# A change to a kernel

A Trainium2 kernel in raw Bass. Each change is traced through the code before it is run; then its result is given, and at the end why.

## The inputs

From the reference program:

~~~python
D_MODEL = 2048
BATCH = 1
SEQ = 256
DEPTH = 1
GRID_W = 64
CTX_LEN = 256
RWKV_HEADS = 16
RWKV_HEAD_DIM = 64
RWKV_WIDTH = RWKV_HEADS * RWKV_HEAD_DIM
DECAY_LORA = 96
ICL_LORA = 96
GATE_LORA = 64
RWKV_GN_EPS = 64e-5
GLA_HEADS = 4
GLA_KEY_DIM = 128
GLA_VAL_DIM = 256
GLA_QK_WIDTH = GLA_HEADS * GLA_KEY_DIM
GLA_V_WIDTH = GLA_HEADS * GLA_VAL_DIM
GLA_GATE_LORA = 16
GLA_TAU = 16.0
GLA_CHUNK = 64
GLA_NORM_EPS = 1e-5
D_FF_RAW = -(-8 * D_MODEL // 3)
D_FF = -(-D_FF_RAW // 256) * 256
NORM_EPS = 1e-6
RWKV_SPLITS = (RWKV_WIDTH, RWKV_WIDTH, RWKV_WIDTH, DECAY_LORA, DECAY_LORA, ICL_LORA, ICL_LORA, GATE_LORA)
GLA_SPLITS = (GLA_QK_WIDTH, GLA_QK_WIDTH, GLA_V_WIDTH, GLA_V_WIDTH, GLA_GATE_LORA, GLA_GATE_LORA)
RWKV_IN = sum(RWKV_SPLITS)
MIX_IN = RWKV_IN + sum(GLA_SPLITS)
N_IN = MIX_IN + 2 * D_MODEL
kernel_name = 'hybrid_rwkv7_gla_gated_dit_block'
~~~

The reference program's inputs, by name, type and shape:

~~~text
x: float32 [1, 256, 2048]
c: float32 [1, 2048]
ctx: float32 [1, 256, 2048]
c_ctx: float32 [2048]
ada_w: float32 [1, 2048, 12288]
ada_b: float32 [1, 12288]
norm_pre_mix: float32 [1, 2048]
norm_post_mix: float32 [1, 2048]
norm_pre_ffn: float32 [1, 2048]
norm_post_ffn: float32 [1, 2048]
w_in: float32 [1, 2048, 10720]
shift_mu: float32 [1, 3520]
rwkv_w0: float32 [1, 2, 1024]
rwkv_w2: float32 [1, 2, 96, 1024]
rwkv_a0: float32 [1, 2, 1024]
rwkv_a2: float32 [1, 2, 96, 1024]
rwkv_g2: float32 [1, 64, 1024]
rwkv_k_k: float32 [1, 1024]
rwkv_k_a: float32 [1, 1024]
rwkv_r_k: float32 [1, 16, 64]
rwkv_ln_g: float32 [1, 1024]
rwkv_ln_b: float32 [1, 1024]
w_rwkv_up: float32 [1, 1024, 2048]
gla_alpha_up: float32 [1, 2, 16, 512]
gla_alpha_b: float32 [1, 2, 512]
gla_norm_g: float32 [1, 1024]
w_gla_up: float32 [1, 1024, 2048]
w_out: float32 [1, 2048, 2048]
ffn_w_gate: float32 [1, 2048, 5632]
ffn_w_up: float32 [1, 2048, 5632]
ffn_w_down: float32 [1, 5632, 2048]
~~~

## The kernel

This version passes the check below. Parts that the changes do not touch are left out, as marked.

~~~python
import math
from contextlib import ExitStack
import concourse.bass as bass
from concourse import mybir
D = 2048
SEQ = 256
CTX = 256
GRID_W = 64
GRID_H = SEQ // GRID_W
RH, RD = 16, 64
RW = RH * RD
LORA = 96
GLORA = 64
GH, GK, GV = 4, 128, 256
GQW, GVW = GH * GK, GH * GV
GLR = 16
FF = 5632
P = 128
KT = D // P
TOK = CTX + SEQ
RWKV_IN = 3 * RW + 4 * LORA + GLORA
MIX_IN = RWKV_IN + 2 * GQW + 2 * GVW + 2 * GLR
PAIRS = RW // P
C = 64
NCH = TOK // C
NORM_EPS = 1e-6
# ... lines 27 to 47 left out
N_PX = 86
LORA_COLS = [3 * RW + LORA * n for n in range(5)]
LORA_TILES = [[(3 * RW + P * n, P)] for n in range(3)]
LORA_TILES += [[(3 * RW + 3 * P, RWKV_IN - 3 * RW - 3 * P), (RWKV_IN + 2 * GQW + 2 * GVW, 2 * GLR)]]
LORA_WIDE = [sum(w for _, w in tile) for tile in LORA_TILES]
def lora_rows(px, at, n):
    return px.rearrange("f p t -> (f p) t")[T_LORA * P + at:T_LORA * P + at + n, :]
RAW = 4
TILE = 2048
KH = 8
LATE = 2 * KT
LATE_N = 6 * KT - LATE
LATE_CW = 2048
LATE_FOLDS = LATE_N * P // LATE_CW
def b32(ap):
    return ap.bitcast(f32)
def hybrid_block(nc, A, out):
# ... lines 65 to 68 left out
    def sem(name):
        live.append(nc.alloc_semaphore(name=name))
        return live[-1]
# ... lines 72 to 86 left out
    px = dram("px_scratch", (N_PX, P, TOK))
# ... lines 88 to 93 left out
    def alloc(stack, name, shape, dt=f32):
        return stack.enter_context(nc.sbuf_tensor(name, shape, dt))
    def psum(stack, name, cols):
        cols = -(-cols // 512) * 512
        return stack.enter_context(nc.psum_tensor(name, [P, cols], f32))
    with top:
        ident = alloc(top, "ident", [P, P])
        ones = alloc(top, "ones", [P, P])
        head_ones = alloc(top, "head_ones", [P, P])
        prm = alloc(top, "prm", [P, PROWS * P])
        modv = alloc(top, "modv", [P, 6 * KT, 2])
# ... lines 105 to 108 left out
        def col(name, n=0, w=1):
            return prm[:, COL[name] + n:COL[name] + n + w]
        class Raw:
            def __init__(self, tag, slots):
                self.slots = slots
                self.landed = [nc.alloc_semaphore(name=f"{tag}_w_landed{n}") for n in range(RAW)]
# ... lines 115 to 134 left out
            def load(self, eng, src, m, t, shape):
                s = m % self.R
                if self.prefetched and isinstance(t, int) and t < self.R:
                    return
                if not (isinstance(t, int) and t < self.R):
                    lo = self.lo_odd if m % 2 else self.lo_even
                    eng.wait_ge(lo, halves(t, 1 - self.R // 2))
                w = shape[0] * shape[1]
                eng.dma_start(self.raw[:, s, 0:w].rearrange("p (k n) -> p k n", k=shape[0]), src)\
                   .then_inc(self.landed[s], 16)
            def load_beside(self, eng, sources, m, t):
                s, wide = m % self.R, sum(n for _, n in sources)
                eng.wait_ge(self.lo_odd if m % 2 else self.lo_even, halves(t, 1 - self.R // 2))
                at = 0
                for src, n in sources:
                    eng.dma_start(self.raw[:, s, 0:KT * wide].rearrange("p (k n) -> p k n", k=KT)[:, :, at:at + n], src)\
                       .then_inc(self.landed[s], 16)
                    at += n
# ... lines 153 to 157 left out
            def split_hi(self, act, m, t, w=TILE, extra=0):
                s = m % self.R
                act.wait_ge(self.landed[s], landings(t, self.landed_before + 16 * extra))
                if not (isinstance(t, int) and t < self.S):
                    act.wait_ge(self.used, t - self.S + 1)
                act.activation(self.hi[:, m % self.S, 0:w], self.raw[:, s, 0:w], ACT.Copy)\
                   .then_inc(self.hi_done, 1)
            def split_lo(self, eng, m, t, w=TILE):
                s = m % self.R
                eng.wait_ge(self.hi_done, t + 1)
                eng.tensor_tensor(self.lo[:, m % self.S, 0:w], self.raw[:, s, 0:w],
                                  b32(self.hi[:, m % self.S, 0:w]), ALU.subtract)\
                   .then_inc(self.lo_odd if m % 2 else self.lo_even, 1)
            def wait_split(self, pe, m, t):
                pe.wait_ge(self.lo_odd if m % 2 else self.lo_even, halves(t, 1))
        class Tile:
            def __init__(self, i, per, const):
                self.i, self.per, self.const = i, per, const
# ... lines 176 to 196 left out
        def mm3(pe, o, wh, wl, xh, xl, first, last):
            pe.matmul(o, wh, xh, start=first, stop=False)
            pe.matmul(o, wh, xl, start=False, stop=False)
            return pe.matmul(o, wl, xh, start=False, stop=last)
        def mm_wide(pe, o, wh, wl, x, k, first, last):
            both, hi = o.rearrange("p (a t) -> p a t", a=2), o[:, 0:SEQ]
# ... lines 203 to 207 left out
        ph_hx, ph_h = ExitStack(), ExitStack()
        tail_at = -(-nc.sbuf_base // 32) * 32
        with ph_hx:
# ... lines 211 to 220 stand in the diff
                raw.close()
                end_phase()
# ... lines 223 to 229 left out
def phase_inputs(nc, A, env):
    alloc, psum, sem, col = (env[k] for k in ("alloc", "psum", "sem", "col"))
    ident, ones, head_ones, prm, modv = (env[k] for k in ("ident", "ones", "head_ones", "prm", "modv"))
    h_hi, h_lo = env["h_hi"], env["h_lo"]
    one_minus_mu, half_mu, one_minus_ka = env["one_minus_mu"], env["half_mu"], env["one_minus_ka"]
    raw, siluc = env["raw"], env["siluc"]
# ... lines 236 to 251 left out
        q, at = COL[name], 0
# ... lines 253 to 256 left out
    s_const = sem("i_constants_made")
    s_prow = sem("i_param_rows_landed")
    s_prmT = sem("i_params_transposed")
    s_prm = sem("i_params_ready")
# ... lines 261 to 272 stand in the diff
    s_rowc = sem("i_ada_row_copied")
# ... lines 274 to 277 left out
    s_hh = sem("i_h_hi_ready")
    s_hl, s_hlo = sem("i_h_lo_even_ready"), sem("i_h_lo_odd_ready")
    ada = A["ada_w"].rearrange("a (k p) n -> p (a k) n", p=P)
    CW = 512
    PANELS = LATE * P // CW
    TILES = 4 * PANELS
    def panel(p):
        return p // 2 + PANELS // 2 * (p % 2)
    with ExitStack() as st:
        prow = alloc(st, "prow", [P, PROWS, P])
        xt = alloc(st, "xt", [P, 2, D])
        fm = alloc(st, "fm", [P, KT, TOK])
# ... lines 290 to 305 stand in the diff
            eng.tensor_tensor(h_lo[:, k, :], hbuf[:, k % 2, :], b32(h_hi[:, k, :]), ALU.subtract)\
               .then_inc(done_sem, 1)
        tokens = [(xt[:, 0], A["ctx"][0, 0:P, :]), (xt[:, 1], A["ctx"][0, P:2 * P, :]),
                  (x_rows[:, 0], A["x"][0, 0:P, :]), (x_rows[:, 1], A["x"][0, P:2 * P, :])]
        with nc.Block() as block:
# ... lines 311 to 333 left out
            def _(sp):
                for n, (to, src) in enumerate(tokens):
                    sp.dma_start(to, src).then_inc(s_xt[n], 16)
                for t in range(TILES):
                    if t >= RAW:
                        sp.wait_ge(s_used, t - RAW + 1)
# ... lines 340 to 345 stand in the diff
                    sp.dma_start(raw.slots[:, n].rearrange("p (k n) -> p k n", k=shape[0]), src)\
                      .then_inc(raw.landed[n], 16)
# ... lines 348 to 368 stand in the diff
                    for f in range(4):
# ... lines 370 to 381 stand in the diff
                for t in range(TILES):
                    p, q = t // 4, t % 4
                    pe.wait_ge(raw.landed[t % RAW], 16 * (t // RAW + 1))
                    for g in range(4):
# ... lines 386 to 430 stand in the diff
                dve.tensor_tensor(siluc[:].rearrange("p v k -> p (v k)"), c, sigc[:], ALU.mult)
# ... lines 432 to 438 stand in the diff
                dve.tensor_scalar(half_mu[:], mu, 0.5, None, ALU.mult)
                dve.tensor_scalar(one_minus_ka[:], col("rwkv_k_a", 0, PAIRS), -1.0, 1.0, ALU.mult, ALU.add)
                def row(p):
                    dve.wait_ge(s_used, 4 * p + 4)
                    if p >= 2:
                        dve.wait_ge(s_modp, p - 1)
                    dve.tensor_copy(rows[:, p % 2, :], p_row[p % 2][:]).then_inc(s_rowc, 1)
                def mod(p):
                    at = 4 * panel(p)
                    dve.wait_ge(s_modp, p + 1)
# ... lines 449 to 458 stand in the diff
                    dve.scalar_tensor_tensor(out=gain[:, at, :], in0=modv[:, KT + 4 * j:KT + 4 * j + 4, :], scalar=1.0,
# ... lines 460 to 466 stand in the diff
                        for v, lo in ((1, 0), (0, CTX)):
                            last = dve.tensor_scalar(hbuf[:, k % 2, lo:lo + CTX], fm[:, k, lo:lo + CTX],
                                                     gain[:, k, v:v + 1], modv[:, k, v:v + 1], ALU.mult, ALU.add)
# ... lines 470 to 488 stand in the diff
                    mod(2 * j + 1)
                    group(j)
# ... lines 491 to 497 left out
def phase_w_in(nc, A, env):
    alloc, psum, sem, Ring = (env[k] for k in ("alloc", "psum", "sem", "Ring"))
    h_hi, h_lo, px = env["h_hi"], env["h_lo"], env["px"]
# ... lines 501 to 517 stand in the diff
            for seg in W_IN_SEGMENTS:
                n = seg[1] // 2
# ... lines 520 to 523 left out
        def start(i, before):
            return isinstance(i, int) and i + before == 0
# ... lines 526 to 535 left out
        with nc.Block() as block:
            @block.sync
            def _(sp):
                def body(seg, i, before, prev):
                    for m in range(4):
# ... lines 541 to 544 left out
                        elif m < 3 and prev:
                            late.load(sp, prev[0], prev[1], 2 * m + 2, 2 * m + 4)
# ... lines 547 to 564 stand in the diff
                                  .rearrange("f p t -> p f t"), stage[:, g, :, toks(seg)]).then_inc(s_out[g], 16)
                def body(seg, i, before, prev):
                    for m in range(4):
                        ring.split_hi(act, m, tile_no(i, 4, m + 4 * before))
                        if m == 1 and not (isinstance(i, int) and i == 0):
# ... lines 570 to 583 stand in the diff
            def _(pool):
                def body(seg, i, before, prev):
# ... lines 586 to 603 stand in the diff
                            dve.wait_ge(s_evac, i * 2 + (2 * b + g))
                        dve.tensor_copy(low[:], both[:, :, SEQ:]).then_inc(s_low, 1)
                        dve.wait_ge(s_low, i * 2 + (2 * (wide_before(before) - back) + g + 1))
                        dve.tensor_tensor(stage[:, g, :, CTX:], both[:, :, 0:SEQ], low[:], ALU.add).then_inc(s_evac, 1)
                    else:
                        dve.tensor_copy(stage[:, g], both).then_inc(s_evac, 1)
                def body(seg, i, before, prev):
                    ring.split_lo(dve, 0, tile_no(i, 4, 4 * before))
                    if not (isinstance(i, int) and i == 0):
                        copy(seg, i, before, 1, 1)
# ... lines 614 to 648 stand in the diff
                def body(seg, i, before, prev):
                    ts = slice(0, TOK)
                    for g in range(2):
                        if not start(i, before):
                            pe.wait_ge(s_evac, i * 2 + (2 * before + g - 1))
                        for q in range(2):
                            m = 2 * g + q
                            ring.wait_split(pe, m, tile_no(i, 4, m + 4 * before))
                            s = m % ring.S
                            for f in range(2):
                                o = pp[g][:, f * TOK:(f + 1) * TOK]
                                for k in range(KH):
                                    at = slice(k * 256 + f * P, k * 256 + (f + 1) * P)
                                    kk = KH * q + k
                                    if seg[2]:
                                        last = mm_wide(pe, o, ring.hi[:, s, at], ring.lo[:, s, at], h_x, kk, kk == 0,
                                                       kk == KT - 1)
                                        continue
# ... lines 667 to 689 stand in the diff
        alloc, sem = env["alloc"], env["sem"]
        self.w = A["ada_w"].rearrange("a (k p) n -> p (a k) n", p=P)
        self.c, self.acc = env["siluc"], env["late_acc"]
        self.raw = env["hx"][:].rearrange("p (a k) t -> p a (k t)", a=2)
        self.landed = [sem(f"late_ada_landed{n}") for n in range(2)]
        self.used = sem("late_ada_used")
        self.base, n = {}, 0
        for key, seg in enumerate(W_IN_SEGMENTS):
            self.base[key] = n
            n += len(LATE_STEPS[key]) * (seg[1] // 2)
    def steps(self, seg, i, lo, hi, back=0):
# ... lines 701 to 709 left out
    def load(self, eng, seg, i, lo, hi, back=0):
        for i, c, t, kk, cg in self.steps(seg, i, lo, hi, back):
            if not (isinstance(i, int) and t < 2):
                eng.wait_ge(self.used, i * c + (t - 1))
            at = LATE * P + cg * LATE_CW
            eng.dma_start(self.raw[:, t % 2], self.w[:, bass.ds(kk, 1), at:at + LATE_CW]
                          .rearrange("p k n -> p (k n)")).then_inc(self.landed[t % 2], 16)
    def accumulate(self, dve, seg, i, lo, hi):
        for i, c, t, kk, cg in self.steps(seg, i, lo, hi):
# ... lines 719 to 731 left out
    def __init__(self, stack, env, A):
        nc, alloc = env["nc"], env["alloc"]
        self.w = A["w_in"].rearrange("a (k p) n -> p (a k) n", p=P)
        self.hx, self.px, self.live = env["hx"], env["px"], env["live"]
        self.raw = alloc(stack, "gate_w", [P, 2, TILE])
        self.stage = alloc(stack, "gate_stage", [P, self.STAGES, SEQ])
        self.landed = [nc.alloc_semaphore(name=f"gate_w_landed{n}") for n in range(2)]
        self.used = nc.alloc_semaphore(name="gate_w_used")
        self.copied = nc.alloc_semaphore(name="gate_copied")
        self.stored = [nc.alloc_semaphore(name=f"gate_stored{n}") for n in range(self.STAGES)]
    def begin(self, first, tiles, banks):
        self.first, self.tiles, self.banks = first, tiles, banks
# ... lines 744 to 746 left out
    def load(self, eng, t):
        t += self.first
        if t >= 2:
            eng.wait_ge(self.used, t - 1)
        at = MIX_IN + P * t
        eng.dma_start(self.raw[:, t % 2].rearrange("p (k n) -> p k n", k=KT), self.w[:, :, at:at + P])\
           .then_inc(self.landed[t % 2], 16)
# ... lines 754 to 766 left out
        at = self.first + t
# ... lines 768 to 773 left out
        at = self.first + t
# ... lines 775 to 781 left out
    alloc, psum, sem, col, px = (env[k] for k in ("alloc", "psum", "sem", "col", "px"))
# ... lines 783 to 795 left out
    s_kx, s_sq, s_ss, s_mx, s_nrm = (sem(f"r_{n}") for n in
                                     ("k_scaled", "k_squared", "k_square_sums", "norm_floored", "norm_ready"))
# ... lines 798 to 836 left out
        gates = env["gates"].begin(GLA_GATES, 2 * KT - GLA_GATES - Gates.SCAN,
                      [psum(st, f"r_pg{n}", 512) for n in range(2)])
# ... lines 839 to 851 left out
                def load(j):
                    if j >= 2:
                        sp.wait_ge(s_mk, j - 1)
                        sp.wait_ge(s_nk, j - 1)
                        sp.wait_ge(s_nr, j - 1)
                    for n, t in enumerate((T_K, T_V)):
                        sp.dma_start(pad[:, j % 2, n, :, 1:SEQ + 1], px[t + j].rearrange("p (s t) -> p s t", s=2))\
                          .then_inc(s_in[j % 2], 16)
                    sp.dma_start(rpad[:, j % 2, 1:SEQ + 1], px[T_R + j, :, CTX:]).then_inc(s_in[j % 2], 16)
# ... lines 861 to 1069 left out
    alloc, psum, sem = (env[k] for k in ("alloc", "psum", "sem"))
# ... lines 1071 to 1099 left out
        xt = pair_of("xt", [U8, C])
# ... lines 1101 to 1105 left out
        S = pair_of("S", [U8, C])
# ... lines 1107 to 1112 left out
        gates = env["gates"].begin(2 * KT - Gates.SCAN, Gates.SCAN, [pb[1][:, 0:BANK]])
# ... lines 1114 to 1246 left out
                def turn(c, d, l, src):
                    dve.transpose(turned[d][:], src).then_inc(sm("turned", d), 1)
                    dve.wait_ge(sm("turned", d), c * GROW + (l + 1))
                    dve.tensor_tensor(quads(step[d][:]), quads(turned[d][:]), mask(LEVEL + l, d), ALU.mult)\
                       .then_inc(sm("step", d), 1)
# ... lines 1252 to 1595 left out
def phase_gla(nc, A, out, env):
    alloc, psum, sem, col, px = (env[k] for k in ("alloc", "psum", "sem", "col", "px"))
    ident, ones, yb_d = (env[k] for k in ("ident", "ones", "yb_d"))
    BT = SEQ // P
    LEVELS = 8
    VT = GVW // P
    ORDER = [(l, d) for l in range(LEVELS) for d in range(2)]
    (s_w, s_lx, s_q, s_k, s_v, s_g, s_zero, s_z, s_zc, s_abs, s_exp, s_ln, s_la, s_b, s_qp, s_kp, s_vp, s_vt, s_vtc,
     s_be, s_bx, s_kc, s_kt, s_ktc, s_S, s_Sc, s_qb, s_qbm, s_diff, s_e, s_Q, s_K, s_att, s_sel, s_sel2, s_o, s_oc,
     s_osq, s_oss, s_std, s_sqrt, s_rec, s_sig, s_silu, s_yb1, s_yb, s_st, s_v2, s_mask) = \
# ... lines 1606 to 1617 left out
    with ExitStack() as st:
# ... lines 1619 to 1632 left out
        B = [alloc(st, f"B{d}", [P, GH, TOK]) for d in range(2)]
# ... lines 1634 to 1639 stand in the diff
        K = alloc(st, "K", [P, 2, GH, SEQ])
# ... lines 1641 to 1644 left out
        pl = [psum(st, f"pl{n}", 512) for n in range(4)]
        po = [psum(st, f"po{n}", 512) for n in range(4)]
        s_lp, s_lc = sem("g_late_sums"), sem("g_late_modulation_ready")
# ... lines 1648 to 1653 stand in the diff
                sp.wait_ge(s_zero, 1)
                for d in range(2):
                    sp.dma_start(up[GLR * d:GLR * d + GLR, d, :], A["gla_alpha_up"][0, d]).then_inc(s_w, 16)
# ... lines 1657 to 1665 stand in the diff
                sp.dma_start(gr[:], rows(T_GG, VT, CTX)).then_inc(s_g, 16)
                for t in range(2, GLA_GATES):
# ... lines 1668 to 1763 left out
            def _(dve):
# ... lines 1765 to 1770 left out
                dve.tensor_reduce(fold[:], ident[:].rearrange("p (b j) -> p j b", j=32).unsqueeze(1)
                                  .broadcast_to([P, 4, 32, 4]), mybir.AxisListType.X, ALU.add).then_inc(s_fold, 1)
# ... lines 1773 to 1783 stand in the diff
                                             in0=zb[d][:].rearrange("p h t -> p (h t)"), scalar=0.0,
# ... lines 1785 to 1844 left out
                dve.reciprocal(rec, rec).then_inc(s_rec, 1)
# ... lines 1846 to 1852 left out
                for f in range(VT):
                    dve.wait_ge(s_yb1, f + 1)
# ... lines 1855 to 1867 stand in the diff
                    if n >= 4:
# ... lines 1869 to 1875 stand in the diff
                    if n < 4:
# ... lines 1877 to 1943 left out
                for h in range(GH):
                    pe.wait_ge(s_osq, h + 1)
                    for f in range(2):
# ... lines 1947 to 1953 stand in the diff
    return p[:].rearrange("p (f a t) -> p f a t", f=2, a=2)[:, :, part]
# ... lines 1955 to 1964 left out
    psum, sem, Ring, col, ident, ones = (env[k] for k in ("psum", "sem", "Ring", "col", "ident", "ones"))
    tile_no, bodies, mm_wide, modv, px = (env[k] for k in ("tile_no", "bodies", "mm_wide", "modv", "px"))
    post_d, head_ones, row_d = (env[k] for k in ("post_d", "head_ones", "row_d"))
    s_pin, s_mean, s_cen, s_sq, s_var, s_ve, s_sqrt, s_rec, s_spread, s_gn, s_aff, s_b, s_y, s_pick = \
# ... lines 1969 to 1974 left out
    s_gcol, s_gcst, s_row, s_x, s_o, s_osq, s_og, s_ms_sum, s_ms, s_std, s_r, s_x1, s_x1sq, s_diag, s_T, s_hb, s_hhi, s_hlo = (sem(f"o_{n}") for n in (
            "gain_columns", "gain_rows_stored", "gain_row_landed", "x_landed", "out_ready", "out_squared", "out_gained",
            "squares_added", "mean_squares", "std", "rstd", "x1_ready", "x1_squared", "diagonals", "h_transposed", "h_ready", "h_hi",
            "h_lo"))
# ... lines 1979 to 1992 left out
    sq = place("b_sq", 80, [P, PAIRS, SEQ])
    post = place("b_post", 88, [P, 2 * PAIRS, SEQ])
    gated = place("m_gated", 104, [P, KT, SEQ])
    low = place("m_low", 120, [P, 2, SEQ])
    gate = place("m_gate", 122, [P, 2, 2, SEQ])
    work = place("m_work", 126, [P, 2, 2, SEQ])
    row = place("o_gain_row", 64, [P, D])
# ... lines 2000 to 2005 left out
    stage = place("f_stage", 130, [P, 2, SEQ])
    x = place("o_x", 132, [P, 2, D])
    hb = place("o_h", 148, [P, 2, 2, SEQ])
    junk = place("o_junk", 152, [P, 512])
    junk_x = place("o_junk_x", 82, [P, 512])
    diag = place("o_diag", 154, [P, 2, P])
# ... lines 2012 to 2016 left out
    stat = place("o_stat", 81, [P, 4, 5])
# ... lines 2018 to 2026 left out
        ring = Ring(st, "m", raw, 0, parts=(slots, m_lo_ring))
# ... lines 2028 to 2493 left out
                def turn(p, b):
                    if p >= 4:
                        pe.wait_ge(s_hb, 2 * p - 6)
                    for f in range(2):
                        k = 2 * p + f
                        at = f * SEQ + b * P
                        last = pe.matmul(pT[p % 4][:, at:at + P], x[:, b, k * P:(k + 1) * P], diag[:, b, :],
                                         start=True, stop=True)
                    if b:
                        last.then_inc(s_T, 1)
# ... lines 2504 to 2574 left out
    alloc, end_phase = env["alloc"], env["end_phase"]
    tail_at, gates = env["tail_at"], env["gates"]
# ... lines 2577 to 2582 left out
        raw = env["Raw"]("t", place("t_w_raw", -32, [P, RAW, TILE]))
# ... lines 2584 to 2627 left out
def kernel(**inputs):
# ... lines 2629 to 2632 left out
    arrays, A = {}, {}
    for name in _INS:
        a = np.ascontiguousarray(inputs[name])
        arrays[f"in_{name}"] = a
        A[name] = nc.dram_tensor(f"in_{name}", a.shape, mybir.dt.from_np(a.dtype), kind="ExternalInput").ap()
    for name, a in consts().items():
        arrays[name] = a
        A[name] = nc.dram_tensor(name, a.shape, f32, kind="ExternalInput").ap()
# ... lines 2641 to 2644 left out
~~~

## The check

Each version is built for the chip and then run in the instruction-level simulator with its race detector on. The run must end, and the outputs must be finite and agree with the reference within bounds. A version can fail by a data race, a semaphore race, a deadlock, NaN or inf, wrong values, a read of memory that it has not written, or a refusal by the build. The simulator fills memory that was never written with NaN and refuses most reads of bytes that still belong to an earlier tile. The race detector takes semaphore waits and drains, with what follows from them, as order. Queue order serves between TensorE's matmuls and transposes, except in the row-tile case below; on another engine it does not order a compute instruction's write after an earlier compute instruction's read, whatever the distance. It also counts as data races, when nothing orders them, two engines on one PSUM bank and 32-partition quadrant, reads included; two matmuls from different row tiles of one tiling mode into one bank and quadrant; and two Pool instructions in which different Q7 cores both read or both write the same 16 partitions, the cores being counted from each operand's start partition. A wait on an engine's compute instruction covers its earlier compute instructions. Most reads of SBUF or PSUM bytes last written under another tensor's name are refused, padding included.

## Change 1, to the kernel above

~~~diff
--- before.py
+++ after.py
@@ -211,10 +211,12 @@
             hx = alloc(ph_hx, "h_of_x", [P, KT, SEQ])
             late_sum = alloc(ph_hx, "late_sum", [P, LATE_N * P // 32])
             with ph_h:
-                late_acc = alloc(ph_h, "late_acc", [P, LATE_N * P])
                 h_pair = alloc(ph_h, "h", [P, 2, KT, TOK], f32r)
                 h_hi, h_lo = h_pair[:, 0], h_pair[:, 1]
                 raw = Raw("h", alloc(ph_h, "h_w_raw", [P, RAW, TILE]))
+                late_at = nc.sbuf_base + 4 * (2 * RAW * TILE + 2 * SEQ)
+                late_acc = nc.alloc_sbuf_tensor_at("late_acc", [P, LATE_N * P], f32, offset=late_at)
+                early = EarlyLora(ph_h, locals(), A)
                 phase_inputs(nc, A, locals())
                 end_phase()
                 phase_w_in(nc, A, locals())
@@ -261,12 +263,14 @@
     s_xt = [sem(f"i_tokens_landed{n}") for n in range(4)]
     s_xT = sem("i_tokens_transposed")
     s_fm = sem("i_tokens_evacuated")
-    s_sq = sem("i_squares_ready")
-    s_ss = sem("i_square_sums_added")
-    s_ssall = sem("i_square_sums_ready")
+    s_sq = sem("i_squares_summed")
+    s_ms = sem("i_mean_squares_ready")
     s_std = sem("i_std_ready")
     s_rstd = sem("i_rstd_ready")
-    s_nrm = sem("i_normalised")
+    s_diag = sem("i_diagonals_ready")
+    s_ew = [sem(f"i_early_w_landed{n}") for n in range(2)]
+    s_ehi, s_elo, s_eused = sem("i_early_w_hi"), sem("i_early_w_lo"), sem("i_early_w_used")
+    early = env["early"]
     s_sig = sem("i_c_sigmoid")
     s_sc = sem("i_c_silu")
     s_used = sem("i_ada_tile_used")
@@ -290,16 +294,18 @@
         c_cols = alloc(st, "c_cols", [P, KT, 32])
         sigc = alloc(st, "sigc", [P, 2 * KT])
         sel = alloc(st, "sel", [P, 2])
-        sq = env["late_acc"][:].rearrange("p (k t) -> p k t", k=KT)
         x_rows = env["hx"][:].rearrange("p k t -> p (k t)").rearrange("p (n d) -> p n d", n=2)
-        rstd = alloc(st, "rstd", [P, TOK])
+        stat = alloc(st, "i_stat", [P, 2, 4])
+        diag = alloc(st, "i_diag", [P, 4, P])
         hbuf = alloc(st, "hbuf", [P, 2, TOK])
         rows = alloc(st, "ada_rows", [P, 2, CW])
         gain = alloc(st, "gain", [P, KT, 2])
         p_row = [psum(st, f"p_row{n}", CW) for n in range(2)]
         p_col = psum(st, "p_col", 512)
-        p_xT = [psum(st, f"p_xT{n}", TOK) for n in range(2)]
-        p_ss = psum(st, "p_ss", TOK)
+        p_xT = early.banks[2:4]
+        e_n = early.WIDE * KT // early.GROUPS
+        e_raw = [xt[:, n, 0:e_n] for n in range(2)]
+        junk = fm[:].rearrange("p k t -> p (k t)")
         def low(eng, k, done_sem):
             eng.wait_ge(s_h, k + 1)
             eng.wait_ge(s_hh, k + 1)
@@ -340,6 +346,13 @@
                     at = panel(t // 4) * CW
                     sp.dma_start(raw.slots[:, t % RAW].rearrange("p (k n) -> p k n", k=4),
                                  ada[:, 4 * (t % 4):4 * (t % 4) + 4, at:at + CW]).then_inc(raw.landed[t % RAW], 16)
+                    if t % 8 == 7:
+                        j = t // 8
+                        if j == 0:
+                            sp.wait_ge(s_xT, 16)
+                        if j >= 2:
+                            sp.wait_ge(s_elo, j - 1)
+                        early.load(sp, e_raw[j % 2], j, s_ew[j % 2])
                 sources, shape = first_w_in(A)
                 for n, src in enumerate(sources):
                     sp.wait_ge(s_used, TILES - RAW + 1 + n)
@@ -348,21 +361,25 @@
             @block.tensor
             def _(pe):
                 pe.wait_ge(s_const, 3)
-                def turn(n):
-                    pe.wait_ge(s_xt[n], 16)
-                    for g in range(4):
-                        b = 4 * n + g
-                        if b >= 2:
-                            pe.wait_ge(s_fm, b - 1)
-                        for f in range(4):
-                            last = pe.transpose(p_xT[b % 2][:, f * P:(f + 1) * P],
-                                                tokens[n][0][:, (4 * g + f) * P:(4 * g + f + 1) * P], ident[:])
-                        last.then_inc(s_xT, 1)
-                def square_sums(q):
-                    pe.wait_ge(s_sq, q + 1)
-                    for k in range(4 * q, 4 * q + 4):
-                        last = pe.matmul(p_ss[:], ones[:], sq[:, k, :], start=k == 0, stop=k == KT - 1)
-                    last.then_inc(s_ss, 1)
+                def turn(b):
+                    g, n = b // 4, b % 4
+                    if b >= 2:
+                        pe.wait_ge(s_fm, b - 1)
+                    for f in range(4):
+                        last = pe.matmul(p_xT[b % 2][:, f * P:(f + 1) * P],
+                                         tokens[n][0][:, (4 * g + f) * P:(4 * g + f + 1) * P], diag[:, n, :],
+                                         start=True, stop=True)
+                    last.then_inc(s_xT, 1)
+                def early_product(j, o):
+                    if o == 0:
+                        pe.wait_ge(s_elo, j + 1)
+                        pe.wait_ge(s_fm, 16)
+                        pe.wait_ge(s_hh, 4 * j + 4)
+                        pe.wait_ge(s_hl, 2 * j + 2)
+                        pe.wait_ge(s_hlo, 2 * j + 2)
+                    last = early.multiply(pe, j, o)
+                    if o == 3:
+                        last.then_inc(s_eused, 1)
                 def columns(p):
                     pe.wait_ge(s_rowc, p + 1)
                     pe.wait_ge(s_modc, p)
@@ -370,12 +387,13 @@
                         last = pe.matmul(p_col[:, 2 * f:2 * f + 2], rows[:, p % 2, f * P:(f + 1) * P], sel[:],
                                          start=True, stop=True)
                     last.then_inc(s_modp, 1)
-                turn(0)
                 pe.wait_ge(s_prow, 16 * len(pieces))
                 for r in range(PROWS):
                     last = pe.transpose(p_col[:, r * P:(r + 1) * P], prow[:, r, :], ident[:])
                 last.then_inc(s_prmT, 1)
-                turn(1)
+                pe.wait_ge(s_diag, 4)
+                for b in range(4):
+                    turn(b)
                 pe.wait_ge(s_const, 10)
                 pe.wait_ge(s_prm, 1)
                 pe.wait_ge(s_sc, 1)
@@ -386,45 +404,60 @@
                         last = pe.matmul(p_row[p % 2][32 * g:32 * g + 32, :], c_cols[:, 4 * q + g, :],
                                          raw.slots[:, t % RAW, g * CW:(g + 1) * CW], start=q == 0, stop=q == 3)
                     last.then_inc(s_used, 1)
-                    if t < 2:
-                        turn(2 + t)
-                    if 4 <= t < 8:
-                        square_sums(t - 4)
+                    if t < 4:
+                        for b in range(4 + 3 * t, 7 + 3 * t):
+                            turn(b)
                     if q == 0 and p:
                         columns(p - 1)
+                    if t >= 12 and t % 8 >= 4 and t < TILES - 2:
+                        early_product(t // 8 - 1, t % 4)
                 columns(PANELS - 1)
+                for o in (2, 3):
+                    early_product(PANELS // 2 - 2, o)
             @block.scalar
             def _(act):
                 act.wait_ge(s_const, 1)
                 for tile, row, n, w, src in pieces:
                     act.dma_start(prow[row:row + n, tile, 0:w], src).then_inc(s_prow, 16)
+                for n in range(4):
+                    act.wait_ge(s_xt[n], 16)
+                    act.activation(junk[:, n * D:(n + 1) * D], tokens[n][0], ACT.Square, accum_out=stat[:, 0, n:n + 1])\
+                       .then_inc(s_sq, 1)
+                act.wait_ge(s_ms, 1)
+                act.activation(stat[:, 1, :], stat[:, 1, :], ACT.Sqrt).then_inc(s_std, 1)
                 act.wait_ge(s_prm, 1)
                 act.activation(sigc[:], prm[:, COL["c"]:COL["c"] + 2 * KT], ACT.Sigmoid).then_inc(s_sig, 1)
-                act.wait_ge(s_fm, 16)
-                for q in range(4):
-                    act.activation(sq[:, 4 * q:4 * q + 4, :], fm[:, 4 * q:4 * q + 4, :], ACT.Square).then_inc(s_sq, 1)
-                act.wait_ge(s_ssall, 1)
-                act.activation(rstd[:], rstd[:], ACT.Sqrt).then_inc(s_std, 1)
                 for k in range(KT):
                     if k % 4 == 0:
-                        act.wait_ge(s_nrm, k // 4 + 1)
+                        act.wait_ge(s_fm, k + 4)
                         act.wait_ge(s_gain, k // 4 + 1)
                     for v, lo in ((1, 0), (0, CTX)):
                         last = act.activation(h_hi[:, k, lo:lo + CTX], fm[:, k, lo:lo + CTX], ACT.Identity,
                                               bias=modv[:, k, v:v + 1], scale=gain[:, k, v:v + 1])
                     last.then_inc(s_hh, 1)
+                    if k % 4 == 3:
+                        j = k // 4
+                        act.wait_ge(s_ew[j % 2], 32 * (j // 2 + 1))
+                        if j >= 2:
+                            act.wait_ge(s_eused, j - 1)
+                        act.activation(early.hi[:, j % 2], e_raw[j % 2], ACT.Copy).then_inc(s_ehi, 1)
             @block.vector
             def _(dve):
                 def evac(b):
+                    g, n = b // 4, b % 4
                     dve.wait_ge(s_xT, b + 1)
-                    dve.tensor_copy(fm[:, 4 * (b % 4):4 * (b % 4) + 4, (b // 4) * P:(b // 4 + 1) * P],
+                    dve.tensor_copy(fm[:, 4 * g:4 * g + 4, n * P:(n + 1) * P],
                                     p_xT[b % 2][:].rearrange("p (f t) -> p f t", f=4)).then_inc(s_fm, 1)
-                for b in range(4):
-                    evac(b)
                 dve.wait_ge(s_prmT, 1)
                 dve.tensor_copy(prm[:], p_col[:, 0:PROWS * P]).then_inc(s_prm, 1)
-                for b in range(4, 6):
-                    evac(b)
+                dve.wait_ge(s_sq, 4)
+                dve.tensor_scalar(stat[:, 1, :], stat[:, 0, :], 1.0 / D, NORM_EPS, ALU.mult, ALU.add).then_inc(s_ms, 1)
+                dve.wait_ge(s_std, 1)
+                dve.reciprocal(stat[:, 1, :], stat[:, 1, :]).then_inc(s_rstd, 1)
+                dve.wait_ge(s_rstd, 1)
+                dve.wait_ge(s_const, 3)
+                for n in range(4):
+                    dve.tensor_scalar(diag[:, n, :], ident[:], stat[:, 1, n:n + 1], None, ALU.mult).then_inc(s_diag, 1)
                 dve.wait_ge(s_prm, 1)
                 dve.wait_ge(s_sig, 1)
                 c = prm[:, COL["c"]:COL["c"] + 2 * KT]
@@ -432,7 +465,7 @@
                 dve.wait_ge(s_const, 4)
                 dve.tensor_tensor(c_cols[:, :, 0:2].rearrange("p k v -> p v k"), c.rearrange("p (v k) -> p v k", v=2),
                                   sigc[:].rearrange("p (v k) -> p v k", v=2), ALU.mult).then_inc(s_sc, 1)
-                for b in range(6, 16):
+                for b in range(16):
                     evac(b)
                 mu = prm[:, COL["mu"]:COL["mu"] + 29]
                 dve.tensor_scalar(one_minus_mu[:], mu, -1.0, 1.0, ALU.mult, ALU.add)
@@ -449,10 +482,6 @@
                     dve.tensor_tensor(modv[:, at:at + 4, :], p_col[:, 0:8].rearrange("p (f v) -> p f v", v=2),
                                       col("ada_b", at, 4).unsqueeze(2).broadcast_to([P, 4, 2]), ALU.add)\
                        .then_inc(s_modc, 1)
-                def normalised(j):
-                    at = slice(4 * j, 4 * j + 4)
-                    dve.tensor_tensor(fm[:, at, :], fm[:, at, :], rstd[:].unsqueeze(1).broadcast_to([P, 4, TOK]),
-                                      ALU.mult).then_inc(s_nrm, 1)
                 def group(j):
                     dve.wait_ge(s_modc, 2 * j + 2)
                     at = slice(4 * j, 4 * j + 4)
@@ -460,7 +489,7 @@
                                              in1=col("norm_pre_mix", 4 * j, 4).unsqueeze(2).broadcast_to([P, 4, 2]),
                                              op0=ALU.add, op1=ALU.mult).then_inc(s_gain, 1)
                     dve.wait_ge(s_gain, j + 1)
-                    dve.wait_ge(s_nrm, j + 1)
+                    dve.wait_ge(s_fm, 16)
                     for k in range(4 * j, 4 * j + 4):
                         if k >= 2:
                             dve.wait_ge(s_hlo if k % 2 else s_hl, k // 2)
@@ -470,19 +499,10 @@
                         last.then_inc(s_h, 1)
                         if k % 2 == 0:
                             low(dve, k, s_hl)
-                row(0)
-                mod(0)
-                dve.wait_ge(s_ss, 4)
-                dve.tensor_scalar(rstd[:], p_ss[:], 1.0 / D, NORM_EPS, ALU.mult, ALU.add).then_inc(s_ssall, 1)
-                row(1)
-                dve.wait_ge(s_std, 1)
-                dve.reciprocal(rstd[:], rstd[:]).then_inc(s_rstd, 1)
-                dve.wait_ge(s_rstd, 1)
-                normalised(0)
-                mod(1)
-                group(0)
-                for j in range(1, 4):
-                    normalised(j)
+                    dve.wait_ge(s_ehi, j + 1)
+                    dve.tensor_tensor(early.lo[:, j % 2], e_raw[j % 2], b32(early.hi[:, j % 2]), ALU.subtract)\
+                       .then_inc(s_elo, 1)
+                for j in range(4):
                     row(2 * j)
                     mod(2 * j)
                     row(2 * j + 1)
@@ -501,17 +521,18 @@
     tile_no, bodies, mm3, mm_wide = (env[k] for k in ("tile_no", "bodies", "mm3", "mm_wide"))
     h_x = env["h_pair"][:, :, :, CTX:]
     s_low, s_hx = sem("w_in_low_half_copied"), sem("w_in_h_of_x_rejoined")
-    s_flip, s_fold = sem("w_in_late_transposed"), sem("w_in_late_folded")
-    hx, late_acc, late_sum = env["hx"], env["late_acc"], env["late_sum"]
+    s_early, s_ecopy = sem("w_in_lora_made"), sem("w_in_lora_copied")
+    hx, early = env["hx"], env["early"]
     s_evac = sem("w_in_group_copied")
     s_out = [sem(f"w_in_group_stored{g}") for g in range(2)]
     w = A["w_in"].rearrange("a (k p) n -> p (a k) n", p=P)
     n_bodies = sum(s[1] for s in W_IN_SEGMENTS) // 2
     with ExitStack() as st:
         ring = Ring(st, "p", env["raw"], LATE * P // 512 * 4)
-        stage = alloc(st, "stage", [P, 2, 2, TOK])
+        low = alloc(st, "p_low", [P, 2, SEQ])
+        assert nc.sbuf_base == env["late_at"]
+        stage = nc.alloc_sbuf_tensor_at("stage", [P, 2, 2, TOK], f32, offset=env["late_at"] + 4 * LATE_N * P)
         late = LateModulation(st, env, A)
-        low = alloc(st, "p_low", [P, 2, SEQ])
         pp = [psum(st, f"p_in{g}", 2 * TOK) for g in range(2)]
         def segments(eng, body):
             before, prev = 0, None
@@ -547,18 +568,12 @@
                         elif m == 3:
                             late.load(sp, seg, i, 0, 2)
                 segments(sp, body)
-                for n, tile in enumerate(LORA_TILES):
-                    t = 4 * n_bodies + n
-                    ring.load_beside(sp, [(w[:, :, c:c + wide], wide) for c, wide in tile], t, t)
             @block.scalar
             def _(act):
                 def store_lora(n):
-                    act.wait_ge(s_evac, 2 * n_bodies + n + 1)
-                    act.dma_start(lora_rows(px, P * n, LORA_WIDE[n]), stage[0:LORA_WIDE[n], n % 2, 0, :])\
+                    act.wait_ge(s_ecopy, n + 1)
+                    act.dma_start(lora_rows(px, P * n, LORA_WIDE[n]), stage[0:LORA_WIDE[n], n % 2, n // 2, :])\
                        .then_inc(s_out[n % 2], 16)
-                def split_lora(n):
-                    t = 4 * n_bodies + n
-                    ring.split_hi(act, t, t, KT * LORA_WIDE[n], len(LORA_TILES[n]) - 1)
                 def store(seg, i, before, g, back=0):
                     act.wait_ge(s_evac, i * 2 + (2 * (before - back) + g + 1))
                     act.dma_start(px[bass.ds(i * 4 + (seg[3] + 2 * g - 4 * back), 2), :, toks(seg)]
@@ -570,14 +585,12 @@
                             store(seg, i, before, 1, 1)
                         elif m == 1 and prev:
                             store(*prev, 1)
+                    if start(i, before):
+                        for n in range(4):
+                            store_lora(n)
                     store(seg, i, before, 0)
                 last = segments(act, body)
-                for n in range(3):
-                    split_lora(n)
                 store(*last, 1)
-                split_lora(3)
-                for n in range(4):
-                    store_lora(n)
                 for g in range(2):
                     act.wait_ge(s_out[g], 16 * (n_bodies + 2))
             @block.gpsimd
@@ -586,18 +599,14 @@
                     for m in (1, 3):
                         ring.split_lo(pool, m, tile_no(i, 4, m + 4 * before))
                 segments(pool, body)
-                for n in (1, 3):
-                    t = 4 * n_bodies + n
-                    ring.split_lo(pool, t, t, KT * LORA_WIDE[n])
-                pool.wait_ge(s_fold, LATE_FOLDS)
+                pool.wait_ge(late.used, len(LATE_ORDER))
                 pool.tensor_tensor(hx[:, KH:], b32(h_hi)[:, KH:, CTX:], b32(h_lo)[:, KH:, CTX:], ALU.add).then_inc(s_hx, 1)
             @block.vector
             def _(dve):
                 def copy(seg, i, before, g, back=0):
                     b = before - back
                     dve.wait_ge(ring.used, i * 4 + (4 * b + 2 * g + 2))
-                    if not start(i, b):
-                        dve.wait_ge(s_out[g], i * 16 + 16 * b)
+                    dve.wait_ge(s_out[g], i * 16 + (16 * b + 32))
                     both = pp[g][:].rearrange("p (f t) -> p f t", f=2)
                     if seg[2]:
                         if g or not start(i, b):
@@ -614,35 +623,20 @@
                     elif prev:
                         copy(*prev, 1)
                     late.accumulate(dve, seg, i, 0, 4)
+                    if start(i, before):
+                        for n, wide in enumerate(LORA_WIDE):
+                            dve.wait_ge(s_early, n + 1)
+                            dve.tensor_copy(stage[0:wide, n % 2, n // 2, :], early.banks[n][0:wide, 0:TOK])\
+                               .then_inc(s_ecopy, 1)
                     ring.split_lo(dve, 2, tile_no(i, 4, 2 + 4 * before))
+                    if isinstance(i, int) and i + before == n_bodies - 1:
+                        dve.wait_ge(late.used, len(LATE_ORDER))
+                        dve.tensor_tensor(hx[:, 0:KH], b32(h_hi)[:, 0:KH, CTX:], b32(h_lo)[:, 0:KH, CTX:], ALU.add)\
+                           .then_inc(s_hx, 1)
                     copy(seg, i, before, 0)
                     late.accumulate(dve, seg, i, 4, 8)
-                def fold(n):
-                    dve.wait_ge(late.used, len(LATE_ORDER))
-                    if n >= 2:
-                        dve.wait_ge(s_fold, n - 1)
-                    dve.transpose(late.raw[:, n % 2], late_acc[:, n * LATE_CW:(n + 1) * LATE_CW]).then_inc(s_flip, 1)
-                    dve.wait_ge(s_flip, n + 1)
-                    w_f = LATE_CW // 32
-                    dve.tensor_reduce(late_sum[:, n * w_f:(n + 1) * w_f],
-                                      late.raw[:, n % 2].rearrange("p (b i) -> p b i", i=32),
-                                      mybir.AxisListType.X, ALU.add).then_inc(s_fold, 1)
                 last = segments(dve, body)
-                for n in (0, 2):
-                    t = 4 * n_bodies + n
-                    ring.split_lo(dve, t, t, KT * LORA_WIDE[n])
                 copy(*last, 1)
-                for n, wide in enumerate(LORA_WIDE):
-                    if n < LATE_FOLDS // 2:
-                        fold(2 * n)
-                        fold(2 * n + 1)
-                    if n == LATE_FOLDS // 2:
-                        dve.wait_ge(s_fold, LATE_FOLDS)
-                        dve.tensor_tensor(hx[:, 0:KH], b32(h_hi)[:, 0:KH, CTX:], b32(h_lo)[:, 0:KH, CTX:], ALU.add)\
-                           .then_inc(s_hx, 1)
-                    dve.wait_ge(ring.used, 4 * n_bodies + n + 1)
-                    dve.wait_ge(s_out[n % 2], 16 * (n_bodies + n // 2))
-                    dve.tensor_copy(stage[0:wide, n % 2, 0, :], pp[n % 2][0:wide, 0:TOK]).then_inc(s_evac, 1)
                 dve.wait_ge(s_hx, 2)
             @block.tensor
             def _(pe):
@@ -667,23 +661,42 @@
                                     last = mm3(pe, o, ring.hi[:, s, at], ring.lo[:, s, at], h_hi[:, kk, ts],
                                                h_lo[:, kk, ts], kk == 0, kk == KT - 1)
                             last.then_inc(ring.used, 1)
+                for n in range(len(LORA_TILES)):
+                    early.multiply(pe, early.GROUPS - 1, n).then_inc(s_early, 1)
                 segments(pe, body)
-                for n, wide in enumerate(LORA_WIDE):
-                    t = 4 * n_bodies + n
-                    pe.wait_ge(s_evac, 2 * n_bodies + n - 1)
-                    ring.wait_split(pe, t, t)
-                    for k in range(KT):
-                        at = slice(k * wide, (k + 1) * wide)
-                        last = mm3(pe, pp[n % 2][0:wide, 0:TOK], ring.hi[:, t % ring.S, at],
-                                   ring.lo[:, t % ring.S, at], h_hi[:, k, :], h_lo[:, k, :], k == 0, k == KT - 1)
-                    last.then_inc(ring.used, 1)
-LATE_STEPS = {0: [(1, 0, 0, cg) for cg in range(2)],
+LATE_STEPS = {0: [(1, 0, 0, cg) for cg in range(3)],
               1: [(2, 2 + dk, 0, cg) for dk in range(2) for cg in range(4)],
-              2: [(0, 0, 0, cg) for cg in (2, 3)],
+              2: [(0, k, 0, 3) for k in range(2)],
               3: [(2, 10 + dk, 0, cg) for dk in range(2) for cg in range(4)],
-              4: [(0, 1, 1, 2)]}
+              4: []}
 LATE_ORDER = [(k0 + per * i, cg + step * i) for n, seg in enumerate(W_IN_SEGMENTS) for i in range(seg[1] // 2)
               for per, k0, step, cg in LATE_STEPS[n]]
+class EarlyLora:
+    GROUPS = 4
+    WIDE = sum(LORA_WIDE)
+    def __init__(self, stack, env, A):
+        nc, psum, at = env["nc"], env["psum"], env["late_at"]
+        self.w = A["w_in"].rearrange("a (k p) n -> p (a k) n", p=P)
+        self.mm3, self.h_hi, self.h_lo = env["mm3"], env["h_hi"], env["h_lo"]
+        n = self.WIDE * KT // self.GROUPS
+        self.hi = nc.alloc_sbuf_tensor_at("early_w_hi", [P, 2, n], f32r, offset=at)
+        self.lo = nc.alloc_sbuf_tensor_at("early_w_lo", [P, 2, n], f32r, offset=at + 4 * LATE_CW * 2)
+        self.banks = [psum(stack, f"p_early{o}", TOK) for o in range(len(LORA_TILES))]
+    def load(self, eng, raw, j, landed):
+        k4 = KT // self.GROUPS
+        to = raw.rearrange("p (k n) -> p k n", k=k4)
+        at = 0
+        for c, wide in ((LORA_COLS[0], RWKV_IN - LORA_COLS[0]), (RWKV_IN + 2 * GQW + 2 * GVW, 2 * GLR)):
+            eng.dma_start(to[:, :, at:at + wide], self.w[:, k4 * j:k4 * j + k4, c:c + wide]).then_inc(landed, 16)
+            at += wide
+    def multiply(self, pe, j, o):
+        k4 = KT // self.GROUPS
+        for k in range(k4):
+            at = slice(k * self.WIDE + P * o, k * self.WIDE + P * o + LORA_WIDE[o])
+            kk = k4 * j + k
+            last = self.mm3(pe, self.banks[o][0:LORA_WIDE[o], 0:TOK], self.hi[:, j % 2, at], self.lo[:, j % 2, at],
+                            self.h_hi[:, kk, :], self.h_lo[:, kk, :], kk == 0, kk == KT - 1)
+        return last
 class LateModulation:
     def __init__(self, st, env, A):
         assert sorted(LATE_ORDER) == [(k, cg) for k in range(KT) for cg in range(LATE_N * P // LATE_CW)]
@@ -1634,6 +1647,7 @@
         kc = alloc(st, "kc", [P, GH, CTX])
         kct = alloc(st, "kct", [P, GH, BT, P])
         S = [alloc(st, f"g_S{d}", [P, GH, GV]) for d in range(2)]
+        assert nc.sbuf_base == env["late_at"]
         qb = [alloc(st, f"qb{d}", [P, GH, SEQ]) for d in range(2)]
         E = alloc(st, "E", [P, 2, GH, SEQ])
         Q = alloc(st, "Q", [P, 2, GH, SEQ])
@@ -1648,6 +1662,8 @@
         gates = env["gates"].begin(0, GLA_GATES, po)
         fold = alloc(st, "late_fold", [P, 4, 32])
         s_fold = sem("g_late_fold_made")
+        s_flip, s_flat = sem("g_late_transposed"), sem("g_late_folded")
+        late_acc, late_sum = env["late_acc"], env["late_sum"]
         with nc.Block() as block:
             @block.sync
             def _(sp):
@@ -1657,9 +1673,9 @@
                 sp.dma_start(lx[:], lora_rows(px, RWKV_IN - 3 * RW, 2 * GLR)).then_inc(s_lx, 16)
                 def rows(t0, n, lo):
                     return px[t0:t0 + n, :, lo:].rearrange("f p t -> p f t")
+                gates.load(sp, 0)
                 sp.dma_start(kr[:], rows(T_GK, GH, 0)).then_inc(s_k, 16)
                 sp.dma_start(vr[:], rows(T_GV, VT, 0)).then_inc(s_v, 16)
-                gates.load(sp, 0)
                 gates.load(sp, 1)
                 sp.dma_start(qr[:], rows(T_GQ, GH, CTX)).then_inc(s_q, 16)
                 sp.dma_start(gm[:], A["gla_masks"]).then_inc(s_mask, 16)
@@ -1773,11 +1789,16 @@
                 done(dve.memset(keep[:], 1.0))
                 done(dve.memset(keep[:].rearrange("p h (s t) -> p (h s) t", s=2)[:, :, 0:1], 0.0))
                 done(dve.memset(one[:], 1.0))
-                dve.wait_ge(s_lp, 1)
-                for c in range(4):
-                    q4 = slice(32 * c, 32 * c + 32)
-                    dve.tensor_tensor(env["modv"][q4, LATE:, 0], po[0][q4, c * LATE_N:(c + 1) * LATE_N],
-                                      col("ada_b", LATE, LATE_N)[q4], ALU.add).then_inc(s_lc, 1)
+                for n in range(LATE_FOLDS):
+                    if n >= 2:
+                        dve.wait_ge(s_flat, n - 1)
+                    flipped = B[n % 2][:].rearrange("p h t -> p (h t)")
+                    dve.transpose(flipped, late_acc[:, n * LATE_CW:(n + 1) * LATE_CW]).then_inc(s_flip, 1)
+                    dve.wait_ge(s_flip, n + 1)
+                    w_f = LATE_CW // 32
+                    dve.tensor_reduce(late_sum[:, n * w_f:(n + 1) * w_f], flipped.rearrange("p (b i) -> p b i", i=32),
+                                      mybir.AxisListType.X, ALU.add).then_inc(s_flat, 1)
+                dve.wait_ge(s_flat, LATE_FOLDS)
                 for d in range(2):
                     dve.wait_ge(s_ln, d + 1)
                     dve.scalar_tensor_tensor(out=zb[d][:].rearrange("p h t -> p (h t)"),
@@ -1855,13 +1876,14 @@
                     dve.tensor_tensor(vp[:, f, :].rearrange("p (r c) -> p r c", c=GRID_W),
                                       o[:, f, :].rearrange("p (c r) -> p r c", r=GRID_H),
                                       gr[:, f, :].rearrange("p (r c) -> p r c", c=GRID_W), ALU.mult).then_inc(s_yb, 1)
+                dve.wait_ge(s_lp, 1)
+                for c in range(4):
+                    q4 = slice(32 * c, 32 * c + 32)
+                    dve.tensor_tensor(env["modv"][q4, LATE:, 0], pl[0][q4, c * LATE_N:(c + 1) * LATE_N],
+                                      col("ada_b", LATE, LATE_N)[q4], ALU.add).then_inc(s_lc, 1)
+                dve.wait_ge(s_lc, 4)
             @block.tensor
             def _(pe):
-                pe.wait_ge(s_fold, 1)
-                for c in range(4):
-                    last = pe.matmul(po[0][:, c * LATE_N:(c + 1) * LATE_N], fold[:].rearrange("p c j -> p (c j)"),
-                                     env["late_sum"][:].rearrange("p (n c) -> p c n", c=4)[:, c], start=True, stop=True)
-                last.then_inc(s_lp, 1)
                 pe.wait_ge(s_w, 32)
                 pe.wait_ge(s_lx, 16)
                 for n in range(2 * GH):
@@ -1869,7 +1891,6 @@
                         pe.wait_ge(s_zc, n - 3)
                     pe.matmul(pl[n % 4][:], up[:, n // GH, (n % GH) * P:(n % GH + 1) * P], lx[:], start=True, stop=True)\
                       .then_inc(s_z, 1)
-                pe.wait_ge(s_lc, 4)
                 gates.multiply(pe, 0, 16)
                 pe.wait_ge(s_v, 16)
                 for n in range(2 * VT * BT // 4):
@@ -1947,7 +1968,15 @@
                         last = pe.matmul(pl[h][:, 0:SEQ], ones[:], osq[:, 2 * h + f, :], start=f == 0, stop=f == 1)
                     last.then_inc(s_oss, 1)
                 pe.wait_ge(s_oc, VT // 2)
-                gates.multiply(pe, 112 + 7 * len(ORDER), 64)
+                gates.multiply(pe, 112 + 7 * len(ORDER), 16)
+                pe.wait_ge(s_fold, 1)
+                pe.wait_ge(s_flat, LATE_FOLDS)
+                pe.wait_ge(s_std, GH)
+                for c in range(4):
+                    last = pe.matmul(pl[0][:, c * LATE_N:(c + 1) * LATE_N], fold[:].rearrange("p c j -> p (c j)"),
+                                     late_sum[:].rearrange("p (n c) -> p c n", c=4)[:, c], start=True, stop=True)
+                last.then_inc(s_lp, 1)
+                gates.multiply(pe, 112 + 7 * len(ORDER) + 16, 48)
 def weights(t):
     return t[0, :, :].rearrange("(k p) n -> p k n", p=P)
 def two_banks(p, part):
~~~

### Trace

**Step 1. The diff, hunk by hunk.**
- `hybrid_block`: `late_acc` moves to the fixed offset `late_at`; `early = EarlyLora(...)` is made before both phases.
- Phase-inputs semaphores: the square-sum ones go; `s_ms`, `s_diag`, `s_ew`, `s_ehi`, `s_elo`, `s_eused` arrive.
- Buffers: `stat`, `diag`, `e_raw` over `xt`, `junk` over `fm`; `p_xT` becomes `early.banks[2:4]`.
- sync: an `early.load` at every t with t % 8 == 7.
- tensor: `turn(b)` multiplies by `diag`; `early_product` is added.
- scalar and vector: token squares with `accum_out`, diagonals, early hi/lo split, no `normalised`.
- `phase_w_in`: the LoRA tail goes; `early.multiply` of the last group and the LoRA copies come first; folds move out; `stage` is placed after `late_acc`.
- `LATE_STEPS` is rearranged; `EarlyLora` is added.
- `phase_gla`: folds into `B`, late modulation moved to the end in `pl[0]`, an assert on `late_at`, `gates.load(sp, 0)` earlier.

**Step 2. Sizes.** `LORA_WIDE` is 128, 128, 128 and 64 + 32 = 96, so `WIDE` is 480 and n = 480 * 16 / 4 = 1920. `early_w_hi` is 2 x 1920 words, bytes 0 to 15360 from `late_at`. `early_w_lo` starts 16384 bytes in and ends at 31744. `late_acc` holds `LATE_N * P` = 8192 words, 32768 bytes from the same `late_at`. `late_acc` deliberately shares bytes with both of the others, so its lifetime must be kept apart from theirs. PSUM: phase inputs uses 2 + 1 + 4 = 7 banks, and w_in uses 4 + 4 = 8. That fits eight.

**Step 3. Token turns.** Can the diagonal matmul read `diag` early? DVE increments `s_diag` four times and PE has `pe.wait_ge(s_diag, 4)`. DVE waits `s_sq` 4 before the statistics, then `s_std` and `s_rstd`. `junk` covers 4 * 2048 = 8192 words, all of `fm`. The first `evac` waits `s_xT` 1, which follows `s_diag` 4 and so `s_sq` 4. The ACT writes to `junk` precede it.

**Step 4. Does the start of phase inputs deadlock?** `turn(2)` waits `s_fm` 1. DVE reaches `evac(0)` after `s_prm`, `s_sig` and the diagonals. ACT reaches the sigmoid after `s_ms` and `s_prm`. PE did the parameter transposes first. Every wait has its supplier ahead of it. The turns in t = 0..3 cover b = 4..15, and `turn(b)` needs only `evac(b-2)`.

**Step 5. Early weights, first, middle and last.** j = 0 loads `xt[:, 0]` at t = 7 after `s_xT` 16, when every turn has read `xt`; the ACT squares precede those turns. j = 1 follows on the same queue. j = 2 waits `s_elo` 1, so both the hi and the lo reads of slot 0 are over. j = 3 waits `s_elo` 2. ACT waits 32 on `s_ew[0]` for j = 0 and 64 for j = 2, two DMAs each. For j = 2 it waits `s_eused` 1 before rewriting hi slot 0; DVE waits `s_ehi` 3, which carries that order to lo.

**Step 6. Early products.** With `TILES` = 32, t = 12..15 gives j = 0, t = 20..23 gives j = 1, t = 28, 29 gives j = 2 with o = 0, 1, and the tail does o = 2, 3. At t = 12 PE waits `s_elo` 1, which needs `group(0)`, hence `columns(1)` at t = 8. At t = 20 it needs `columns(3)` from t = 16. Banks 2 and 3 are free after `s_fm` 16. Group 3 is left for w_in. The first matmul of j = 0 has start set and later groups do not, so the bank accumulates as the Trainium skill's PSUM page describes for `first_mm`.

**Step 7. Start of `phase_w_in` on PE.** Before `segments(pe, body)` stands `early.multiply(pe, early.GROUPS - 1, n)` for n = 0..3. Here j = 3 and j % 2 = 1. It reads `self.hi[:, 1, at]`, words 1920..3839 from `late_at`, and `self.lo[:, 1, at]`, words 4096 + 1920 = 6016..7935. For n = 0, k = 0 the slice is words 1920..2047 of the hi area. `s_early` is raised after each n. The phase boundary orders the earlier split with these reads.

**Step 8. What else touches those words?** On DVE the first body runs `ring.split_lo(dve, 0, ...)`, then `late.accumulate(dve, seg, i, 0, 4)`, and only then `if start(i, before): ... dve.wait_ge(s_early, n + 1)`. `LATE_STEPS[0]` gives the first body k = 0 with cg = 0, 1, 2. Column group cg is words cg * 2048 up to (cg + 1) * 2048 of `late_acc`, the layout the folds read back with `n * LATE_CW`. cg 0 writes words 0..2047, overlapping hi slot 1 in 1920..2047. cg 1 writes 2048..4095, covering hi words up to 3839. cg 2 writes 4096..6143, overlapping lo words 6016..6143.

**Step 9. Is an order carried some other way?** The body of `accumulate` is left out but unchanged; its visible partners are `late.landed` and `late.used`. SP issues the first late load at m = 3 of body 0: the ring tiles 0..3 are prefetched and return without a wait, and the load skips `used` for t < 2. `split_lo(dve, 0)` waits `hi_done` 1 from ACT. ACT's `split_hi` for tiles below S waits only the landing; its `store_lora` comes after the splits. None of these descends from a PE instruction of this phase. The `s_early` waits stand after the write. Thus DVE's write of `late_acc` and PE's reads of `early_w_hi` and `early_w_lo` have no order. If DVE lands first, PE also multiplies overwritten words, under another name.

**Step 10. Remaining w_in places.** `LATE_STEPS` must still cover 64 pairs. The old table implies bodies of 2, 4, 1, 3, 2; the new one gives 6 + 32 + 2 + 24 = 64, each once. Seg 0 now has c = 3 with slot `t % 2`; whether i is static there is in left-out lines. The old seg 4 had c = 1 over two bodies, the same parity demand. The hx rejoin waits `late.used` 64 on both engines. Stage copies wait `s_out[g]` at 32 more than before, which matches two LoRA stores per g.

**Step 11. `phase_gla`.** Folds use `B[n % 2]`, 4 * 512 = 2048 words, the right width. `s_flat` n - 1 guards reuse. The new product into `pl[0]` waits `s_std` GH, after the statistics were read; `dve.wait_ge(s_lp, 1)` comes last on DVE, and PE needs nothing later from it. The `late_at` asserts depend on left-out allocations.

**Step 12. Weighing.** The inputs phase closes throughout. The fault is in the first body of w_in: `late.accumulate` may write over early weight slot 1 while PE still reads it, with the `s_early` wait placed after it. The detector goes by waits, so it should report this on any schedule. A named-bytes refusal or wrong values are later forms of the same fault. The forecast is a data race.

Verdict before the run: it fails with a data race (chance of passing: 10 in 100).

### Result

The version failed with a data race.

~~~text
RaceCondition: Single-core race (core 0)
WRITE(late_acc_49) without proper synchronization with prior op READ(early_w_hi_50) which is PE instruction #373, but this WRITE is only synchronized with PE instructions through #371.
Prior Instruction I-1963 :  PE Matmult out=[dt.float32@p_early0_set:[[512, 128], [1, 512]]] in=[dt.float32r@h_set+14336:[[16384, 128], [1, 512]], dt.float32r@early_w_hi_50_set+1920:[[3840, 128], [1, 128]]] start_tensor_calc=False stop_tensor_calc=False tile_size=(128, 128) tile_position=(0, 0) 
Current Instruction I-1584 : DVE TensorScalarPtr wait:S[late_ada_landed0]>=16 out=[dt.float32@late_acc_49_set:[[8192, 128], [1, 2048]]] in=[dt.float32@h_of_x_set:[[4096, 128], [1, 2048]], dt.float32@siluc_set:[[32, 128], [1, 1]]] op0=AluOpType.mult reverse0=False op1=AluOpType.bypass reverse1=False apply_transpose=False is_tensor_scalar_addr=False is_scalar_tensor_tensor=False is_tensor_tensor_scan=False negate_second_output=False  update:S[late_ada_used]++1
~~~

## Trying a fix

Steps 8 and 9 found it: the WRITE of late_acc_49 (I-1584) is the first `late.accumulate`; PE #373 (I-1963), reading early_w_hi_50 from word 1920, is unordered with it. DVE must pass `s_early` 4 before that call; the LoRA copies already wait for it, so they go first.

~~~diff
--- before.py
+++ after.py
@@ -623,5 +623,4 @@
                     elif prev:
                         copy(*prev, 1)
-                    late.accumulate(dve, seg, i, 0, 4)
                     if start(i, before):
                         for n, wide in enumerate(LORA_WIDE):
@@ -629,4 +628,5 @@
                             dve.tensor_copy(stage[0:wide, n % 2, n // 2, :], early.banks[n][0:wide, 0:TOK])\
                                .then_inc(s_ecopy, 1)
+                    late.accumulate(dve, seg, i, 0, 4)
                     ring.split_lo(dve, 2, tile_no(i, 4, 2 + 4 * before))
                     if isinstance(i, int) and i + before == n_bodies - 1:
~~~

After the wait for `s_early` 4, every PE read of the early weights is over before DVE writes `late_acc`. The products need nothing from DVE in this phase, so no cycle arises, and no count changes. The stage begins 32768 bytes past `late_at`, clear of the early weights. The risk left is a fault hidden so far, in the left-out accumulation code or where `phase_gla` places `qb` and its neighbours over `late_acc`. Chance of passing: 87 in 100.

The patched version passed the check.

The run confirms the cure: `s_early` 4 now orders every early product before the `late_acc` writes. What it gives up is an overlap, since the three first late steps no longer run beside the last LoRA products; the diagonals, early weights and late folds all stay. The pass covers the simulator's check and the patched version was not run on a chip. No other printed place needs this mend.

## Why change 1 failed

The stated check decides it: two engines touching the same bytes, at least one of them writing, need semaphore waits or drains, or what follows from them, between them, and a wait placed later in the writer's stream orders nothing before it. DVE's landing wait follows from a DMA, not from PE.

Before the change these lines were safe because no early weights lay under `late_acc`; its earlier use as `sq` ended with the inputs phase. A chip could be harmed: the Trainium skill's architecture page calls unsynchronised access to the same memory a real hazard. Whether the timing loses there was not run.

The trace in hindsight. The forecast of a data race was right. Steps 7, 8 and 9 decided it and hold: the early slot and its words, the late steps placed ahead of the `s_early` waits, and no other order from PE. The body of `accumulate` is left out, so step 8 inferred its write range; the message confirms 2048 words from offset 0 for the first step. Steps 10 and 11 rested partly on left-out lines, for slot parity and the `late_at` assert, and the passing run raised no failure there. The overlaps with column groups 1 and 2 belong to the same fault: in the patched version all three groups are written after the waits.

To carry over. When a fixed-offset buffer overlays a scratch area, work out in words which slot the last reader uses, and check that a wait or drain which orders that reader, directly or through another engine, stands before the first write to those words, not merely somewhere in the same body.
